# A change to a kernel

A Trainium2 kernel in Tile for eight cores. Each change is traced through the code before it is run; then its result is given, and at the end why.

## The inputs

From the reference program:

~~~python
D_MODEL = 1024
BATCH = 1
SEQ = 512
DEPTH = 1
HEAD_DIM = 64
FOX_HEADS = 8
SB_HEADS = 8
FOX_WIDTH = FOX_HEADS * HEAD_DIM
SB_WIDTH = SB_HEADS * HEAD_DIM
MIX_WIDTH = FOX_WIDTH + SB_WIDTH
IN_COLS = 3 * FOX_WIDTH + FOX_HEADS + 3 * SB_WIDTH
Q_BLOCK = 128
FORGET_BIAS_INIT = 3.0
N_EXPERTS = 32
TOP_K = 4
D_FF = D_MODEL
SWIGLU_LIMIT = 7.0
SWIGLU_ALPHA = 1.702
EXPERT_BLOCK = 128
NORM_EPS = 1e-5
kernel_name = "hybrid_fox_stickbreak_moe_layer"
_drawn_inputs = setup_float32
def setup_float32(seed: int = 0) -> dict:
    key = jax.random.key(0)
    ks = jax.random.split(key, 16)
    f32 = jnp.float32
    nrm = lambda k, shp, s: jax.random.normal(k, shp, f32) * s
    return {
        "x": nrm(ks[0], (BATCH, SEQ, D_MODEL), 1.0),
        "attn_norm_g": 1.0 + nrm(ks[1], (D_MODEL,), 0.02),
        "w_in": nrm(ks[2], (D_MODEL, IN_COLS), D_MODEL ** -0.5),
        "b_forget": FORGET_BIAS_INIT + nrm(ks[3], (FOX_HEADS,), 0.1),
        "fox_out_g": 1.0 + nrm(ks[4], (FOX_WIDTH,), 0.02),
        "sb_out_g": 1.0 + nrm(ks[5], (SB_WIDTH,), 0.02),
        "w_out": nrm(ks[6], (MIX_WIDTH, D_MODEL), MIX_WIDTH ** -0.5),
        "ffn_norm_g": 1.0 + nrm(ks[7], (D_MODEL,), 0.02),
        "w_router": nrm(ks[8], (D_MODEL, N_EXPERTS), D_MODEL ** -0.5),
        "b_router": nrm(ks[9], (N_EXPERTS,), 0.01),
        "w_gate_up": nrm(ks[10], (N_EXPERTS, D_MODEL, 2 * D_FF), D_MODEL ** -0.5),
        "b_gate_up": nrm(ks[11], (N_EXPERTS, 2 * D_FF), 0.01),
        "w_down": nrm(ks[12], (N_EXPERTS, D_FF, D_MODEL), D_FF ** -0.5),
        "b_down": nrm(ks[13], (N_EXPERTS, D_MODEL), 0.01),
        "final_norm_g": 1.0 + nrm(ks[14], (D_MODEL,), 0.02),
    }
def setup_float32(seed=0):
    import zlib
    import numpy as np
    out = dict(_drawn_inputs(seed))
    spreads = {}
    factors = {'b_gate_up': 8.0, 'b_down': 8.0, 'final_norm_g': 2.881}
    for name, (base, spread) in spreads.items():
        noise = np.random.default_rng([zlib.crc32(name.encode()), seed]).standard_normal(out[name].shape)
        drawn = base * np.exp(spread * noise) if base else spread * noise
        out[name] = __import__('jax').numpy.asarray(drawn.astype(out[name].dtype))
    for name, factor in factors.items():
        out[name] = (out[name] * factor).astype(out[name].dtype)
    return out
def setup_inputs():
    return {k: jnp.asarray(v).astype(jnp.bfloat16) for k, v in setup_float32(0).items()}
~~~

## The kernel

This version passes the check below. Lines that stand in the diff are not repeated here, as marked.

~~~python
# ... lines 1 to 6 stand in the diff
D = 1024
S = 512
KT = 8
C = 128
NE = 4
# ... lines 12 to 18 stand in the diff
    return {
        "b_forget": (CORES,),
        "w_gate_up": (CORES, None, None),
# ... lines 22 to 27 stand in the diff
    x = ins["x"]
    pid = nc.partition_id()
    def copy(eng, o, i):
        if eng == "a":
            nc.scalar.copy(o, i)
        else:
            nc.vector.tensor_copy(o, i)
    with (
        tc.sbuf_pool(name="pers", bufs=1) as pers,
        tc.sbuf_pool(name="ring", bufs=RING) as ring,
        tc.psum_pool(name="ps", bufs=2) as ps,
    ):
        def psum(tag, shape, dt=F32, name=None):
            return ps.tile(shape, dt, tag=tag, name=name or f"ps_{tag}")
        def const(name, n, base_val, fill, op, base, cm, step, dt=BF16):
            t = pers.tile([128, n], dt, name=name)
            nc.gpsimd.memset(t[:], base_val)
            nc.gpsimd.affine_select(
                out=t[:], in_=t[:], compare_op=op, fill=fill, base=base,
                pattern=[[step, n]], channel_multiplier=cm,
# ... lines 48 to 89 stand in the diff
        wr = pers.tile([128, KT, 32], BF16, name="wr")
        bd = pers.tile([32, D], BF16, name="bd")
# ... lines 92 to 308 stand in the diff
            h2T = at.tile([128, KT, 64], F32, name="h2T")
            nc.vector.tensor_copy(h2T[:], htp[:])
            lgp = psum("C", [64, 32], name="lgp")
            for kt in range(KT):
                nc.tensor.matmul(lgp[:], h2T[:, kt, :], wrf[:, kt, :], start=kt == 0, stop=kt == KT - 1)
            lg = at.tile([64, 32], F32, name="lg")
            nc.vector.tensor_tensor(lg[:], lgp[:], br[:], ALU.add)
            t8 = at.tile([64, 8], F32, name="t8")
# ... lines 317 to 322 stand in the diff
            mr = at.tile([64, 32], F32, name="mr")
# ... lines 324 to 331 stand in the diff
            nc.vector.reciprocal(gs[:], gs[:])
            nc.vector.tensor_scalar(gt[:], gt[:], gs[:], None, ALU.mult)
            nc.vector.tensor_copy(pay[:, D:D + 32], gt[:])
            nc.vector.tensor_tensor(pay[:, D + 32:D + 64], gt[:], pay[:, D:D + 32], ALU.subtract)
            with tc.collective(replica_groups=GROUPS, shared_outs=[h2all[:]], sems=1) as cc:
                (s0,) = cc.sems
                inc = cc.remote_dma_broadcast_einops(
                    h2all[:], pay[:], remote_sem=s0, repeat="R (i j) d -> S (R j) i d", sizes={"i": 4, "j": 16})
                cc.wait_inc(s0, inc, acquire=[h2all[:]])
            gtp = psum("C", [32, 64], BF16, name="gtp")
            nc.tensor.transpose(gtp[:], pay[:, D:D + 32], ident[0:64, 0:64])
            gT = at.tile([32, 64], BF16, name="gT")
            nc.vector.tensor_copy(gT[:], gtp[:])
            for hf in range(2):
# ... lines 346 to 351 stand in the diff
            ghl = mo.tile([128, 4, 2, NE], BF16, name="ghl")
            nc.vector.tensor_copy(
                ghl[:], h2all[:, :, D:D + 64].rearrange("p i (h e) -> p i h e", h=2)[:, :, :, bass.ds(pid * NE, NE)])
# ... lines 355 to 361 stand in the diff
            slot = mo.tile([128, 4, NE], F32, name="slot")
            nc.vector.scalar_tensor_tensor(slot[:], rk[:], 1.0, mk[:], ALU.add, ALU.mult)
            nc.vector.tensor_scalar(slot[:], slot[:], -1.0, None, ALU.add)
            recv = [mo.tile([128, 4, D], BF16, name=f"recv{k}") for k in range(2)]
            send = mo.tile([128, 4, D], BF16, name="send")
            ys = []
            pts = []
            def combine(es, k):
                with tc.collective(replica_groups=GROUPS, shared_outs=[recv[k][:]], sems=4) as cc:
                    for i in range(4):
                        for hf in range(2):
                            op = psum("D", [128, 512], name="sc")
                            for m, e in enumerate(es):
                                nc.tensor.matmul(op[:], pts[e][:, i * 128:(i + 1) * 128],
                                                 ys[e][:, hf * 512:(hf + 1) * 512],
                                                 start=m == 0, stop=m == len(es) - 1)
                            copy("v" if hf else "a", send[:, i, hf * 512:(hf + 1) * 512], op[:])
                    incs = []
                    for i in range(4):
                        incs.append(cc.remote_dma_broadcast_einops(
                            recv[k][:, i, :], send[:, i, :], remote_sem=cc.sems[i], rearrange="R (S j) d -> S (R j) d"))
                    for i in range(4):
                        cc.wait_inc(cc.sems[i], incs[i], acquire=[recv[k][:, i, :]])
# ... lines 385 to 391 stand in the diff
                    for d4 in range(4):
                        dt = hf * 4 + d4
                        for i in range(4):
                            nc.tensor.matmul(xp[:, d4, :], h2all[:, i, dt * 128:(dt + 1) * 128], oh[:, i, :],
                                             start=i == 0, stop=i == 3)
                    copy("v" if hf else "a", xT[:, hf * 4:hf * 4 + 4, :], xp[:])
                gsp = psum("D", [C, 2], name="gsp")
                for i in range(4):
                    nc.tensor.matmul(gsp[:], oh[:, i, :], ghl[:, i, :, e], start=i == 0, stop=i == 3)
                gsl = mo.tile([C, 1], F32, tag="gsl", bufs=2, name="gsl")
                nc.vector.tensor_reduce(gsl[:], gsp[:], AX.X, ALU.add)
                nc.vector.tensor_scalar(gsl[:], gsl[:], 1.0 / 1.702, None, ALU.mult)
                ptp = psum("D", [C, 4, 128], BF16, name="ptp2")
                for i in range(4):
                    nc.tensor.transpose(ptp[:, i, :], oh[:, i, :], ident[:])
                pt = mo.tile([C, S], BF16, name=f"pt{e}")
                copy("a", pt[:], ptp[:].rearrange("p a b -> p (a b)"))
                pts.append(pt)
                acts = mo.tile([128, 8, C], BF16, tag="acts", bufs=2, name="acts")
                for f in range(8):
                    wt = gu_t[e][f]
                    gp = psum("B", [128, 2, C], name="gp")
                    for gu in range(2):
                        for kt in range(KT):
                            nc.tensor.matmul(gp[:, gu, :], wt[:, kt, gu:256:2], xT[:, kt, :],
                                             start=kt == 0, stop=kt == KT - 1)
                    ix = e * 8 + f
                    gg = mo.tile([128, C], BF16, tag="gg", bufs=3, name="gg")
                    nc.vector.tensor_scalar(gg[:], gp[:, 0, :], bgT[:, ix:ix + 1], 7.0, ALU.add, ALU.min)
                    uu = mo.tile([128, C], BF16, tag="uu", bufs=3, name="uu")
                    nc.vector.tensor_scalar(uu[:], gp[:, 1, :], buT[:, ix:ix + 1], 8.0, ALU.add, ALU.min)
                    sg = mo.tile([128, C], BF16, tag="sg", bufs=3, name="sg")
                    nc.scalar.activation(sg[:], gg[:], ACT.Silu, scale=1.702)
                    nc.vector.scalar_tensor_tensor(acts[:, f, :], uu[:], -6.0, sg[:], ALU.max, ALU.mult)
                y = mo.tile([C, D], BF16, name=f"y{e}")
                yps = [psum("C", [C, 512], name="yp0"), psum("C", [C, 512], name="yp1")]
                for f in range(8):
                    for hf in range(2):
                        nc.tensor.matmul(yps[hf][:], acts[:, f, :],
                                         dn_t[e][f // 2][:, f % 2, hf * 512:(hf + 1) * 512],
                                         start=f == 0, stop=f == 7)
                nc.scalar.activation(y[:, 0:512], yps[0][:], ACT.Copy, scale=gsl[:])
                nc.vector.tensor_scalar(y[:, 512:1024], yps[1][:], gsl[:], None, ALU.mult)
                ys.append(y)
                if e == 2:
                    combine([0, 1, 2], 0)
                if e == 3:
                    combine([3], 1)
            acc = [psum("A", [64, 512], name="acc0"), psum("A", [64, 512], name="acc1")]
            n = 0
            for k in range(2):
                for i in range(4):
                    for hf in range(2):
                        nc.tensor.matmul(acc[hf][:], sel[:, i, :], recv[k][:, i, hf * 512:(hf + 1) * 512],
                                         start=n == 0, stop=n == 7)
                    n += 1
            for hf in range(2):
                nc.vector.tensor_tensor(x1[:, hf * 512:(hf + 1) * 512], acc[hf][:], x1[:, hf * 512:(hf + 1) * 512], ALU.add)
# ... lines 450 to 456 stand in the diff
            with tc.collective(replica_groups=GROUPS, shared_outs=[fin[:]], sems=1) as cc:
                (s0,) = cc.sems
                inc = cc.remote_dma_broadcast_einops(fin[:], res[:], remote_sem=s0, repeat="R p d -> S p R d")
                cc.wait_inc(s0, inc, acquire=[fin[:]])
            for i in range(4):
                nc.sync.dma_start(
                    out=out[0, i * 128:(i + 1) * 128, :].rearrange("(r j) d -> j r d", j=16),
                    in_=fin[i * 16:(i + 1) * 16, :, :])
~~~

## The check

Each version is built for the chip and then run in the instruction-level simulator with its race detector on. The run must end, and the outputs must be finite and agree with the reference within bounds. A version can fail by a data race, a semaphore race, a deadlock, NaN or inf, wrong values, a read of memory that it has not written, or a refusal by the build. The simulator fills memory that was never written with NaN and refuses most reads of bytes that still belong to an earlier tile. Tile gives a tile its slot at its first write; tiles of one tag take their slots in the order in which the code first writes them, while other ready work may be reordered; a deadlock over slots is found when the kernel is built. The race detector takes semaphore waits and drains, with what follows from them, as order. Queue order serves between TensorE's matmuls and transposes, except in the row-tile case below; on another engine it does not order a compute instruction's write after an earlier compute instruction's read, whatever the distance. It also counts as data races, when nothing orders them, two engines on one PSUM bank and 32-partition quadrant, reads included; two matmuls from different row tiles of one tiling mode into one bank and quadrant; and two Pool instructions in which different Q7 cores both read or both write the same 16 partitions, the cores being counted from each operand's start partition. A wait on an engine's compute instruction covers its earlier compute instructions. Most reads of SBUF or PSUM bytes last written under another tensor's name are refused, padding included.

## Change 1, to the kernel above

~~~diff
--- before.py
+++ after.py
@@ -1,6 +1,9 @@
+import ml_dtypes
+import numpy as np
 from concourse import bass, mybir
 F32 = mybir.dt.float32
 BF16 = mybir.dt.bfloat16
+F32R = mybir.dt.float32r
 ALU = mybir.AluOpType
 ACT = mybir.ActivationFunctionType
 AX = mybir.AxisListType
@@ -12,7 +15,9 @@
 EPS = 1e-5
 NEG = -1.0e30
 GROUPS = [list(range(8))]
-RING = 25
+RING = 22
+DEPTH = 3
+CT = 1410
 PAY = D + 64
 CORES = ("core_a", "core_b", "hbm")
 def input_shard_spec():
@@ -22,6 +27,22 @@
         "b_gate_up": (CORES, None),
         "w_down": (CORES, None, None),
     }
+def _const_table():
+    t = np.zeros((128, CT), np.float32)
+    p = np.arange(128)[:, None]
+    f = np.arange(128)[None, :]
+    t[:, 0:128] = np.where(f > p, NEG, 0.0)
+    t[:, 128:256] = np.where(p >= f, NEG, 0.0)
+    t[:, 256:384] = p < f
+    t[:, 384:512] = f
+    for i in range(4):
+        for j in range(16):
+            t[j::16, 512 + i * 64 + i * 16 + j] = 1.0
+    t[0:64, 768] = 1.0
+    t[64:128, 769] = 1.0
+    t[:, 770:1282] = p <= np.arange(512)[None, :]
+    t[:, 1282:1410] = -1.0 * (p >= f)
+    return t.astype(ml_dtypes.bfloat16)
 def kernel(tc, ins, outs):
     nc = tc.nc
     out = outs[0]
@@ -48,42 +69,21 @@
             )
             return t
         mhalf = pers.tile([128, 4], F32, name="mhalf")
+        def rsqrt(o, i, n, eps):
+            p, f = i.shape[0], i.shape[1]
+            nc.vector.tensor_scalar(o, i, 1.0 / n, eps, ALU.mult, ALU.add)
+            nc.gpsimd.tensor_tensor(o, o, mhalf[0:p, 0:f], ALU.pow)
+        vec = pers.tile([32, 128], BF16, name="vec")
+        nc.vector.memset(vec[:], 0.0)
+        ident = const("ident", 128, 0.0, 1.0, ALU.not_equal, 0, 1, -1)
         nc.gpsimd.memset(mhalf[:], -0.5)
-        def rsqrt(o, i, eps):
-            p, n = i.shape[0], i.shape[1]
-            nc.vector.tensor_scalar(o, i, eps, None, ALU.add)
-            nc.gpsimd.tensor_tensor(o, o, mhalf[0:p, 0:n], ALU.pow)
-        ident = const("ident", 128, 0.0, 1.0, ALU.not_equal, 0, 1, -1)
-        nident = const("nident", 128, 0.0, -1.0, ALU.not_equal, 0, 1, -1)
-        identf = const("identf", 128, 0.0, 1.0, ALU.not_equal, 0, 1, -1, F32)
-        mfox = const("mfox", 128, 0.0, NEG, ALU.is_ge, 0, 1, -1)
-        msb = const("msb", 128, 0.0, NEG, ALU.is_gt, 0, -1, 1)
-        m01 = const("m01", 128, 1.0, 0.0, ALU.is_gt, 0, -1, 1)
-        uext = const("uext", 512, 1.0, 0.0, ALU.is_ge, 0, -1, 1)
-        nl = const("nl", 128, -1.0, 0.0, ALU.is_ge, 0, 1, -1)
-        ust = const("ust", 128, 1.0, 0.0, ALU.is_gt, 0, -1, 1)
-        nones = pers.tile([128, 128], BF16, name="nones")
-        nc.gpsimd.memset(nones[:], -1.0)
-        ones = pers.tile([128, 128], BF16, name="ones")
-        nc.gpsimd.memset(ones[:], 1.0)
-        ind = pers.tile([128, 2], BF16, name="ind")
-        nc.gpsimd.memset(ind[:], 0.0)
-        nc.gpsimd.memset(ind[0:64, 0:1], 1.0)
-        nc.gpsimd.memset(ind[64:128, 1:2], 1.0)
-        iota = pers.tile([128, C], F32, name="iota")
-        nc.gpsimd.iota(iota[:], [[1, C]], base=0, channel_multiplier=0,
-                       allow_small_or_imprecise_dtypes=True)
-        sel = pers.tile([128, 4, 64], BF16, name="sel")
-        nc.gpsimd.memset(sel[:], 0.0)
-        for i in range(4):
-            for r in range(8):
-                nc.gpsimd.affine_select(
-                    out=sel[:, i, i * 16:(i + 1) * 16], in_=sel[:, i, i * 16:(i + 1) * 16],
-                    compare_op=ALU.not_equal, fill=1.0, base=-16 * r,
-                    pattern=[[-1, 16]], channel_multiplier=1,
-                )
-        vec = pers.tile([32, 128], BF16, name="vec")
-        nc.gpsimd.memset(vec[:], 0.0)
+        ctab = nc.inline_tensor(_const_table(), name="ctab")
+        ct = pers.tile([128, CT], BF16, name="ct")
+        mfox, msb = ct[:, 0:128], ct[:, 128:256]
+        ust, iotab = ct[:, 256:384], ct[:, 384:512]
+        sel = ct[:, 512:768].rearrange("p (i m) -> p i m", i=4)
+        ind = ct[:, 768:770]
+        xt = [None] * 4
         bgu = pers.tile([32, 256], BF16, name="bgu")
         bft = pers.tile([128, 1], BF16, name="bft")
         xo = pers.tile([64, D], BF16, name="xo")
@@ -92,217 +92,255 @@
         br = pers.tile([64, 32], BF16, name="br")
         g2b = pers.tile([64, D], BF16, name="g2b")
         gfb = pers.tile([64, D], BF16, name="gfb")
+        vecT = pers.tile([128, 32], F32, name="vecT")
+        bgT = pers.tile([128, 32], F32, name="bgT")
+        buT = pers.tile([128, 32], F32, name="buT")
+        ones = pers.tile([128, 128], BF16, name="ones")
+        identf = pers.tile([128, 128], F32, name="identf")
+        identr = pers.tile([128, 128], F32R, name="identr")
+        uext = pers.tile([128, 512], F32R, name="uext")
+        nl = pers.tile([128, 128], F32R, name="nl")
+        nones = pers.tile([128, 128], F32R, name="nones")
         h2all = pers.tile([128, 4, PAY], BF16, name="h2all")
-        y_send = pers.tile([128, 4, 128], BF16, name="y_send")
-        y_recv = pers.tile([16, 8, 4, 128], BF16, name="y_recv")
         pay = pers.tile([64, PAY], BF16, name="pay")
         x1 = pers.tile([64, D], F32, name="x1")
-        with tc.sbuf_pool(name="attn", bufs=1) as at:
-            w = at.tile([128, KT, 386], BF16, name="w")
+        wgu = ins["w_gate_up"]
+        wdn = ins["w_down"]
+        gu_t = [[None] * 8 for _ in range(NE)]
+        dn_t = [[None] * 4 for _ in range(NE)]
+        flight = []
+        def bulk(t_out, src):
+            d = nc.sync.dma_start(out=t_out, in_=src)
+            if len(flight) >= DEPTH:
+                tc.add_manual_dep(
+                    d.ins, flight[-DEPTH].ins.name,
+                    mybir.DependencyInfo(mybir.DependencyClass.Sync, mybir.DependencyReason.DATA),
+                    reason="bulk depth")
+            flight.append(d)
+        def chunk(e, c):
+            if c < 8:
+                t = ring.tile([128, 8, 256], BF16, tag="w", name=f"gu{e}_{c}")
+                bulk(t[:], wgu[e].rearrange("(kt p) c -> p kt c", p=128)[:, :, c * 256:(c + 1) * 256])
+                gu_t[e][c] = t
+            else:
+                f = c - 8
+                t = ring.tile([128, 2, D], BF16, tag="w", name=f"dn{e}_{f}")
+                bulk(t[:], wdn[e, f * 256:(f + 1) * 256, :].rearrange("(k p) c -> p k c", p=128))
+                dn_t[e][f] = t
+        def stream(e):
+            for c in range(12):
+                chunk(e, c)
+        a0 = tc.alloc_tile_pool(name="a0", bufs=1)
+        qT = a0.tile([128, S], F32R, name="qT")
+        kT = a0.tile([128, S], F32R, name="kT")
+        v = a0.tile([128, 4, 128], F32R, name="v")
+        spf = a0.tile([128, 4], F32R, name="spf")
+        rs4 = a0.tile([128, 4], F32, name="rs4")
+        nrs4 = a0.tile([128, 4], F32, name="nrs4")
+        rs4r = a0.tile([128, 4], F32R, name="rs4r")
+        rsb = a0.tile([128, S], F32, name="rsb")
+        nbf = a0.tile([128, 1], F32, name="nbf")
+        y_send = a0.tile([128, 4, 128], F32, name="y_send")
+        wo = []
+        with tc.sbuf_pool(name="a1", bufs=1) as at:
+            w = at.tile([128, KT, 386], BF16, name="wqkv")
+            wf = at.tile([128, KT, 386], F32R, name="wf")
             win = ins["w_in"]
             wv = win.rearrange("(kt p) c -> p kt c", p=128)
-            offs = [0, 1544, 512, 2056, 1024, 2568]
-            xt = []
             for i in range(4):
                 t = at.tile([128, D], BF16, name=f"xt{i}")
                 nc.sync.dma_start(out=t[:], in_=x[0, i * 128:(i + 1) * 128, :])
-                xt.append(t)
+                xt[i] = t
             nc.scalar.dma_start(out=vec[0:8, :], in_=ins["attn_norm_g"].rearrange("(a b) -> a b", b=128))
-            nc.scalar.dma_start(out=vec[8:16, 0:64], in_=ins["fox_out_g"].rearrange("(a b) -> a b", b=64))
-            nc.scalar.dma_start(out=vec[8:16, 64:128], in_=ins["sb_out_g"].rearrange("(a b) -> a b", b=64))
-            for n, o in enumerate(offs):
-                nc.sync.dma_start(out=w[:, :, n * 64:(n + 1) * 64], in_=wv[:, :, bass.ds(pid * 64 + o, 64)])
+            for n, o in enumerate([0, 1544, 512, 2056, 1024, 2568]):
+                (nc.scalar if n < 3 else nc.sync).dma_start(
+                    out=w[:, :, n * 64:(n + 1) * 64], in_=wv[:, :, bass.ds(pid * 64 + o, 64)])
             nc.sync.dma_start(out=w[:, :, 384:385], in_=wv[:, :, bass.ds(pid + 1536, 1)], allow_slow_non_contiguous=True)
-            nc.scalar.dma_start(out=bgu[:], in_=ins["b_gate_up"].rearrange("e (f c) -> (e f) c", c=256))
-            nc.scalar.dma_start(out=bft[:], in_=ins["b_forget"][None, :].to_broadcast([128, 1]))
-            for i in range(4):
-                nc.scalar.dma_start(out=xo[i * 16:(i + 1) * 16, :], in_=x[0, bass.ds(pid * 16 + i * 128, 16), :])
-            wgu = ins["w_gate_up"]
-            wdn = ins["w_down"]
-            gu_t = [[None] * 8 for _ in range(NE)]
-            dn_t = [[None] * 4 for _ in range(NE)]
-            def stream(e):
-                for f in range(8):
-                    t = ring.tile([128, 8, 256], BF16, tag="w", name=f"gu{e}_{f}")
-                    nc.sync.dma_start(
-                        out=t[:],
-                        in_=wgu[e].rearrange("(kt p) c -> p kt c", p=128)[:, :, f * 256:(f + 1) * 256],
-                    )
-                    gu_t[e][f] = t
-                for f in range(4):
-                    t = ring.tile([128, 2, D], BF16, tag="w", name=f"dn{e}_{f}")
-                    nc.sync.dma_start(
-                        out=t[:],
-                        in_=wdn[e, f * 256:(f + 1) * 256, :].rearrange("(k p) c -> p k c", p=128),
-                    )
-                    dn_t[e][f] = t
-            wo = []
+            nc.vector.memset(w[:, :, 385:386], 0.0)
+            nc.sync.dma_start(out=ct[:], in_=ctab[:, 0:CT])
+            nc.sync.dma_start(out=bft[:], in_=ins["b_forget"][None, :].to_broadcast([128, 1]))
+            nc.sync.dma_start(out=vec[8:16, 0:64], in_=ins["fox_out_g"].rearrange("(a b) -> a b", b=64))
+            nc.sync.dma_start(out=vec[8:16, 64:128], in_=ins["sb_out_g"].rearrange("(a b) -> a b", b=64))
             for c in range(4):
                 t = ring.tile([128, 2, D], BF16, tag="w", name=f"wo{c}")
                 for b in range(2):
-                    nc.sync.dma_start(out=t[b * 64:(b + 1) * 64], in_=ins["w_out"][b * 512 + c * 128:b * 512 + (c + 1) * 128].rearrange("(r p) d -> p r d", p=64))
+                    bulk(t[b * 64:(b + 1) * 64], ins["w_out"][b * 512 + c * 128:b * 512 + (c + 1) * 128].rearrange("(r p) d -> p r d", p=64))
                 wo.append(t)
-            nc.scalar.dma_start(out=wr[:], in_=ins["w_router"].rearrange("(kt p) e -> p kt e", p=128))
-            nc.scalar.dma_start(out=bd[:], in_=ins["b_down"][:, :])
-            nc.scalar.dma_start(out=br[:], in_=ins["b_router"][None, :].to_broadcast([64, 32]))
-            nc.scalar.dma_start(out=g2b[:], in_=ins["ffn_norm_g"][None, :].to_broadcast([64, D]))
-            nc.scalar.dma_start(out=gfb[:], in_=ins["final_norm_g"][None, :].to_broadcast([64, D]))
-            stream(0)
+            for i in range(4):
+                nc.sync.dma_start(out=xo[i * 16:(i + 1) * 16, :], in_=x[0, bass.ds(pid * 16 + i * 128, 16), :])
+            chunk(0, 0)
+            nc.sync.dma_start(out=wr[:], in_=ins["w_router"].rearrange("(kt p) e -> p kt e", p=128))
+            nc.sync.dma_start(out=br[:], in_=ins["b_router"][None, :].to_broadcast([64, 32]))
+            chunk(0, 1)
+            nc.sync.dma_start(out=bgu[:], in_=ins["b_gate_up"].rearrange("e (f c) -> (e f) c", c=256))
+            nc.sync.dma_start(out=bd[:], in_=ins["b_down"][:, :])
+            chunk(0, 2)
+            nc.sync.dma_start(out=g2b[:], in_=ins["ffn_norm_g"][None, :].to_broadcast([64, D]))
+            nc.sync.dma_start(out=gfb[:], in_=ins["final_norm_g"][None, :].to_broadcast([64, D]))
+            for c in range(3, 12):
+                chunk(0, c)
             stream(1)
-            for gb_ in (g2b, gfb):
-                nc.gpsimd.tensor_scalar(gb_[:], gb_[:], 32.0, None, ALU.mult)
-            vp = psum("A", [128, 32], BF16)
-            nc.tensor.transpose(vp[:], vec[:], ident[0:32, 0:32])
-            vecT = pers.tile([128, 32], F32, name="vecT")
-            nc.vector.tensor_copy(vecT[:, 0:8], vp[:, 0:8])
-            nc.vector.tensor_scalar(vecT[:, 8:16], vp[:, 8:16], float(512 ** 0.5), None, ALU.mult)
-            bgp = psum("A", [128, 2, 32], BF16)
-            nc.tensor.transpose(bgp[:, 0, :], bgu[:, 0:256:2], ident[0:32, 0:32])
-            nc.tensor.transpose(bgp[:, 1, :], bgu[:, 1:256:2], ident[0:32, 0:32])
-            bgT = pers.tile([128, 32], F32, name="bgT")
-            buT = pers.tile([128, 32], F32, name="buT")
-            nc.vector.tensor_copy(bgT[:], bgp[:, 0, :])
-            nc.vector.tensor_scalar(buT[:], bgp[:, 1, :], 1.0, None, ALU.add)
-            nbf = pers.tile([128, 1], F32, name="nbf")
-            nc.vector.tensor_scalar(nbf[:], bft[:], -1.0, None, ALU.mult)
-            hT = at.tile([128, KT, S], BF16, name="hT")
+            vp = psum("A", [128, 8], BF16)
+            nc.tensor.transpose(vp[:], vec[0:8, :], ident[0:8, 0:8])
+            nc.vector.tensor_copy(vecT[:, 0:8], vp[:])
+            xT = at.tile([128, KT, S], F32R, name="xT")
             junk = at.tile([128, D], BF16, name="junk")
-            for kt in range(KT):
-                nc.vector.tensor_scalar(w[:, kt, 0:385], w[:, kt, 0:385], vecT[:, kt:kt + 1], None, ALU.mult)
             for i in range(4):
                 ss = at.tile([128, 1], F32, name=f"ss{i}")
                 nc.scalar.activation(junk[:], xt[i][:], ACT.Square, accum_out=ss[:])
-                rs = at.tile([128, 1], F32, name=f"rs{i}")
-                rsqrt(rs[:], ss[:], D * EPS)
-                nc.vector.tensor_scalar(xt[i][:], xt[i][:], rs[:], 32.0, ALU.mult, ALU.mult)
+                rsqrt(rs4[:, i:i + 1], ss[:], D, EPS)
                 tp = psum("A", [128, KT, 128], BF16)
                 for kt in range(KT):
                     nc.tensor.transpose(tp[:, kt, :], xt[i][:, kt * 128:(kt + 1) * 128], ident[:])
-                copy("v" if i % 2 else "a", hT[:, :, i * 128:(i + 1) * 128], tp[:])
-            qT = at.tile([128, S], BF16, name="qT")
-            kT = at.tile([128, S], BF16, name="kT")
+                nc.vector.tensor_copy(xT[:, :, i * 128:(i + 1) * 128], tp[:])
+            for kt in range(KT):
+                if kt % 2:
+                    nc.scalar.activation(wf[:, kt, :], w[:, kt, :], ACT.Copy, scale=vecT[:, kt:kt + 1])
+                else:
+                    nc.gpsimd.tensor_scalar(wf[:, kt, :], w[:, kt, :], vecT[:, kt:kt + 1], None, ALU.mult)
+            nc.gpsimd.tensor_copy(identr[:], ident[:])
+            nc.gpsimd.tensor_copy(identf[:], ident[:])
+            nc.gpsimd.memset(ones[:], 1.0)
+            nc.gpsimd.tensor_copy(uext[:], ct[:, 770:1282])
+            nc.gpsimd.tensor_copy(nl[:], ct[:, 1282:1410])
+            nc.gpsimd.tensor_scalar(nones[:], ones[:], -1.0, None, ALU.mult)
+            nc.vector.tensor_scalar(nbf[:], bft[:], -1.0, None, ALU.mult)
+            nc.vector.tensor_copy(rs4r[:], rs4[:])
+            nc.vector.tensor_scalar(nrs4[:], rs4[:], -1.0, None, ALU.mult)
             qp = psum("B", [128, S])
             for kt in range(KT):
-                nc.tensor.matmul(qp[:], w[:, kt, 0:128], hT[:, kt, :], start=kt == 0, stop=kt == KT - 1)
-            nc.scalar.activation(qT[:], qp[:], ACT.Copy, scale=0.125)
+                nc.tensor.matmul(qp[:], wf[:, kt, 0:128], xT[:, kt, :], start=kt == 0, stop=kt == KT - 1)
+            rsp = psum("A", [128, S])
+            for i in range(4):
+                nc.tensor.matmul(rsp[:, i * 128:(i + 1) * 128], rs4r[:, i:i + 1].to_broadcast([128, 128]), identr[:],
+                                 start=True, stop=True)
+            nc.scalar.copy(rsb[:], rsp[:])
+            nc.vector.scalar_tensor_tensor(qT[:], qp[:], 0.125, rsb[:], ALU.mult, ALU.mult)
             kp = psum("B", [128, S])
             for kt in range(KT):
-                nc.tensor.matmul(kp[:], w[:, kt, 128:256], hT[:, kt, :], start=kt == 0, stop=kt == KT - 1)
-            nc.vector.tensor_copy(kT[:], kp[:])
-            v = at.tile([128, 4, 128], BF16, name="v")
-            spf = at.tile([128, 4], F32, name="spf")
-            for i in range(4):
-                vps = psum("C", [128, 129])
+                nc.tensor.matmul(kp[:], wf[:, kt, 128:256], xT[:, kt, :], start=kt == 0, stop=kt == KT - 1)
+            nc.vector.tensor_tensor(kT[:], kp[:], rsb[:], ALU.mult)
+            for i in range(4):
+                vps = psum("C", [128, 130])
                 for kt in range(KT):
-                    nc.tensor.matmul(vps[:], hT[:, kt, i * 128:(i + 1) * 128], w[:, kt, 256:385],
+                    nc.tensor.matmul(vps[:], xT[:, kt, i * 128:(i + 1) * 128], wf[:, kt, 256:386],
                                      start=kt == 0, stop=kt == KT - 1)
-                nc.vector.tensor_copy(v[:, i, :], vps[:, 0:128])
-                nc.scalar.activation(spf[:, i:i + 1], vps[:, 128:129], ACT.Softplus, bias=nbf[:], scale=-1.0)
-            spl = at.tile([128, 2, 4], BF16, name="spl")
-            nc.vector.tensor_copy(spl[:, 0, :], spf[:])
-            nc.vector.tensor_tensor(spl[:, 1, :], spf[:], spl[:, 0, :], ALU.subtract)
-            cps = psum("A", [128, S])
-            n = 0
-            for i in range(4):
-                for hl in range(2):
-                    nc.tensor.matmul(cps[:, i * 128:], spl[:, hl, i:i + 1].to_broadcast([128, 128]),
-                                     uext[:, 0:S - i * 128], start=n == 0, stop=n == 7)
-                    n += 1
-            cb = at.tile([128, S], F32, name="cb")
-            nc.scalar.copy(cb[:], cps[:])
+                nc.scalar.activation(spf[:, i:i + 1], vps[:, 128:129], ACT.Softplus, bias=nbf[:], scale=nrs4[:, i:i + 1])
+                nc.vector.tensor_scalar(v[:, i, :], vps[:, 0:128], rs4[:, i:i + 1], None, ALU.mult)
+        a2 = tc.alloc_tile_pool(name="a2", bufs=1, reuse_waits="tile")
+        y_recv = a2.tile([16, 8, 4, 128], F32, name="y_recv")
+        wof = a2.tile([128, 8, D], F32R, name="wof")
+        yn = a2.tile([128, 8, 128], F32R, name="yn")
+        for r in range(8):
+            nc.gpsimd.tensor_copy(wof[:, r, :], wo[r // 2][:, r % 2, :])
+        nc.gpsimd.memset(yn[:].bitcast(F32), 0.0)
+        with tc.sbuf_pool(name="a3", bufs=1, reuse_waits="tile") as at:
             zps = []
             sps = []
             for kb in range(4):
                 z = psum("B" if kb < 2 else "C", [128, S - kb * 128], name=f"z{kb}")
                 nc.tensor.matmul(z[:], kT[64:128, kb * 128:(kb + 1) * 128], qT[64:128, kb * 128:],
-                                 start=True, stop=True)
-                sp = at.tile([128, S - kb * 128], F32, name=f"sp{kb}")
+                                 start=True, stop=False)
+                nc.tensor.matmul(z[:, 0:128], ident[:], msb, start=False, stop=True)
+                sp = at.tile([128, S - kb * 128], F32R, name=f"sp{kb}")
                 nc.scalar.activation(sp[:], z[:], ACT.Softplus)
-                hi = at.tile([128, S - kb * 128], BF16, name=f"hi{kb}")
-                lo = at.tile([128, S - kb * 128], BF16, name=f"lo{kb}")
-                nc.vector.tensor_tensor(sp[:, 0:128], sp[:, 0:128], m01[:], ALU.mult)
-                nc.vector.tensor_copy(hi[:], sp[:])
-                nc.vector.tensor_tensor(lo[:], sp[:], hi[:], ALU.subtract)
                 zps.append(z)
-                sps.append((hi, lo))
-            aT = []
-            for kb in range(4):
-                z = zps[kb]
-                for k2 in range(kb, 4):
-                    o = (k2 - kb) * 128
-                    nc.tensor.matmul(z[:, o:], nl[:] if k2 == kb else nones[:], sps[k2][0][:],
-                                     start=False, stop=True, skip_group_check=True)
-                nc.tensor.matmul(z[:], nident[:], sps[kb][1][:], start=False, stop=True, skip_group_check=True)
-                nc.tensor.matmul(z[:, 0:128], ident[:], msb[:], start=False, stop=True, skip_group_check=True)
-                a = at.tile([128, S - kb * 128], BF16, name=f"aT{kb}")
-                nc.scalar.activation(a[:], z[:], ACT.Exp)
-                aT.append(a)
-            for i in range(4):
+                sps.append(sp)
+            cps = psum("A", [128, S])
+            for i in range(4):
+                nc.tensor.matmul(cps[:, i * 128:], spf[:, i:i + 1].to_broadcast([128, 128]),
+                                 uext[:, 0:S - i * 128], start=i == 0, stop=i == 3)
+            cb = at.tile([128, S], F32, name="cb")
+            nc.vector.tensor_copy(cb[:], cps[:])
+            aT = [None] * 4
+            def fox(i):
                 n = (i + 1) * 128
                 sp_ = psum("D", [128, S], name="sfox")
                 nc.tensor.matmul(sp_[:, 0:n], qT[0:64, i * 128:n], kT[0:64, 0:n], start=True, stop=False)
-                nc.tensor.matmul(sp_[:, i * 128:n], ident[:], mfox[:], start=False, stop=True)
+                nc.tensor.matmul(sp_[:, i * 128:n], ident[:], mfox, start=False, stop=True)
                 L = at.tile([128, S], F32, tag="L", bufs=2, name="L")
                 mx = at.tile([128, 1], F32, tag="mx", bufs=2, name="mx")
                 nc.vector.tensor_tensor(L[:, 0:n], sp_[:, 0:n], cb[:, 0:n], ALU.add)
                 nc.vector.tensor_reduce(mx[:], L[:, 0:n], AX.X, ALU.max, negate=True)
-                P = at.tile([128, S], BF16, tag="P", bufs=2, name="P")
+                P = at.tile([128, S], F32, tag="P", bufs=2, name="P")
                 den = at.tile([128, 1], F32, tag="den", bufs=2, name="den")
                 nc.scalar.activation(P[:, 0:n], L[:, 0:n], ACT.Exp, bias=mx[:], accum_out=den[:])
                 rd = at.tile([128, 1], F32, tag="rd", bufs=2, name="rd")
                 nc.vector.reciprocal(rd[:], den[:])
-                ptp = psum("A", [128, 4, 128], BF16, name="ptp")
+                ptp = psum("A", [128, 4, 128], F32, name="ptp")
                 for kb in range(i + 1):
-                    nc.tensor.transpose(ptp[:, kb, :], P[:, kb * 128:(kb + 1) * 128], ident[:])
-                PT = at.tile([128, 4, 128], BF16, tag="PT", bufs=2, name="PT")
+                    nc.tensor.transpose(ptp[:, kb, :], P[:, kb * 128:(kb + 1) * 128], identf[:])
+                PT = at.tile([128, 4, 128], F32R, tag="PT", bufs=2, name="PT")
                 nc.vector.tensor_copy(PT[:, 0:i + 1, :], ptp[:, 0:i + 1, :])
                 yp = psum("A", [128, 64], name="yfox")
                 for kb in range(i + 1):
                     nc.tensor.matmul(yp[:], PT[:, kb, :], v[:, kb, 0:64], start=kb == 0, stop=kb == i)
                 nc.vector.tensor_scalar(y_send[:, i, 0:64], yp[:], rd[:], None, ALU.mult)
+            def suffix(kb):
+                z = zps[kb]
+                for k2 in range(kb, 4):
+                    o = (k2 - kb) * 128
+                    nc.tensor.matmul(z[:, o:], nl[:] if k2 == kb else nones[:], sps[k2][:],
+                                     start=False, stop=True, skip_group_check=True)
+                a = at.tile([128, S - kb * 128], F32R, name=f"aT{kb}")
+                nc.scalar.activation(a[:], z[:], ACT.Exp)
+                aT[kb] = a
+            def sby(i):
                 ysb = psum("D", [128, 64], name="ysb")
                 for kb in range(i + 1):
                     o = (i - kb) * 128
                     nc.tensor.matmul(ysb[:], aT[kb][:, o:o + 128], v[:, kb, 64:128], start=kb == 0, stop=kb == i)
                 nc.vector.tensor_copy(y_send[:, i, 64:128], ysb[:])
+            for i in range(4):
+                fox(i)
+                suffix(i)
+                sby(i)
             with tc.collective(replica_groups=GROUPS, shared_outs=[y_recv[:]], sems=1) as cc:
                 (s0,) = cc.sems
                 inc = cc.remote_dma_broadcast_einops(
                     y_recv[:], y_send[:], remote_sem=s0, rearrange="R (S j) i d -> S j R i d")
                 cc.wait_inc(s0, inc, acquire=[y_recv[:]])
-            ytp = psum("A", [128, 8, 64], BF16, name="ytp")
+        with tc.sbuf_pool(name="a4", bufs=1, reuse_waits="tile") as at:
+            vp2 = psum("C", [128, 16], BF16, name="vp2")
+            nc.tensor.transpose(vp2[:], vec[0:16, :], ident[0:16, 0:16])
+            nc.vector.tensor_copy(vecT[:, 8:16], vp2[:, 8:16])
+            bgp = psum("C", [128, 2, 32], BF16, name="bgp")
+            nc.tensor.transpose(bgp[:, 0, :], bgu[:, 0:256:2], ident[0:32, 0:32])
+            nc.tensor.transpose(bgp[:, 1, :], bgu[:, 1:256:2], ident[0:32, 0:32])
+            nc.vector.tensor_copy(bgT[:], bgp[:, 0, :])
+            nc.vector.tensor_scalar(buT[:], bgp[:, 1, :], 1.0, None, ALU.add)
+            wrf = at.tile([128, KT, 32], F32, name="wrf")
+            nc.gpsimd.tensor_copy(wrf[:], wr[:])
+            ytp = psum("A", [128, 8, 64], F32, name="ytp")
             for r in range(8):
                 for i in range(4):
-                    nc.tensor.transpose(ytp[:, r, i * 16:(i + 1) * 16], y_recv[:, r, i, :], ident[0:16, 0:16])
+                    nc.tensor.transpose(ytp[:, r, i * 16:(i + 1) * 16], y_recv[:, r, i, :], identf[0:16, 0:16])
             ysq = at.tile([128, 8, 64], BF16, name="ysq")
             nc.scalar.activation(ysq[:], ytp[:], ACT.Square)
             yg = at.tile([128, 8, 64], F32, name="yg")
             nc.vector.tensor_tensor(yg[:], ytp[:], vecT[:, 8:16].unsqueeze(2).to_broadcast([128, 8, 64]), ALU.mult)
             ssp = psum("A", [64, 2], name="ssp")
             for r in range(8):
-                nc.tensor.matmul(ssp[:], ysq[:, r, :], ind[:], start=r == 0, stop=r == 7)
+                nc.tensor.matmul(ssp[:], ysq[:, r, :], ind, start=r == 0, stop=r == 7)
             rsy = at.tile([64, 2], F32, name="rsy")
-            rsqrt(rsy[:], ssp[:], 512 * EPS)
-            rse = at.tile([64, 2, 64], F32, name="rse")
+            rsqrt(rsy[:], ssp[:], 512, EPS)
+            rse = at.tile([64, 2, 64], F32R, name="rse")
             nc.vector.tensor_copy(rse[:], rsy[:].unsqueeze(2).to_broadcast([64, 2, 64]))
-            rsb = psum("A", [128, 64], name="rsb")
-            nc.tensor.matmul(rsb[:], rse[:].rearrange("p a b -> p (a b)"), identf[0:64, 0:64], start=True, stop=True)
-            yn = at.tile([128, 8, 64], BF16, name="yn")
-            nc.vector.tensor_tensor(yn[:], yg[:], rsb[:].unsqueeze(1).to_broadcast([128, 8, 64]), ALU.mult)
+            rsb2 = psum("A", [128, 64], name="rsb2")
+            nc.tensor.matmul(rsb2[:], rse[:].rearrange("p a b -> p (a b)"), identr[0:64, 0:64], start=True, stop=True)
+            nc.vector.tensor_tensor(yn[:, :, 0:64], yg[:], rsb2[:].unsqueeze(1).to_broadcast([128, 8, 64]), ALU.mult)
             for hf in range(2):
-                op = psum("B", [64, 512], name="op")
+                op = psum("B", [128, 512], name="op")
                 for r in range(8):
-                    nc.tensor.matmul(op[:], yn[:, r, :], wo[r // 2][:, r % 2, hf * 512:(hf + 1) * 512], start=r == 0, stop=r == 7)
-                nc.vector.tensor_tensor(x1[:, hf * 512:(hf + 1) * 512], op[:], xo[:, hf * 512:(hf + 1) * 512], ALU.add)
+                    nc.tensor.matmul(op[:], yn[:, r, :], wof[:, r, hf * 512:(hf + 1) * 512], start=r == 0, stop=r == 7)
+                nc.vector.tensor_tensor(x1[:, hf * 512:(hf + 1) * 512], op[0:64, :], xo[:, hf * 512:(hf + 1) * 512], ALU.add)
             j2 = at.tile([64, D], BF16, name="j2")
             ss2 = at.tile([64, 1], F32, name="ss2")
             nc.scalar.activation(j2[:], x1[:], ACT.Square, accum_out=ss2[:])
-            rsqrt(ss2[:], ss2[:], D * EPS)
+            rsqrt(ss2[:], ss2[:], D, EPS)
             h2f = at.tile([64, D], F32, name="h2f")
             nc.vector.scalar_tensor_tensor(h2f[:], x1[:], ss2[:], g2b[:], ALU.mult, ALU.mult)
             nc.scalar.copy(pay[:, 0:D], h2f[:])
-            wrf = at.tile([128, KT, 32], F32, name="wrf")
-            nc.vector.tensor_copy(wrf[:], wr[:])
             htp = psum("C", [128, KT, 64], name="htp")
             for kt in range(KT):
                 nc.tensor.transpose(htp[:, kt, :], h2f[:, kt * 128:(kt + 1) * 128], identf[0:64, 0:64])
@@ -317,6 +355,8 @@
             nc.vector.max(t8[:], lg[:])
             nmx = at.tile([64, 1], F32, name="nmx")
             nc.vector.tensor_scalar(nmx[:], t8[:, 0:1], -1.0, None, ALU.mult)
+            ex = at.tile([64, 32], F32, name="ex")
+            nc.scalar.activation(ex[:], lg[:], ACT.Exp, bias=nmx[:])
             v8 = at.tile([64, 8], F32, name="v8")
             nc.vector.memset(v8[:], -3.0e38)
             nc.vector.tensor_copy(v8[:, 0:4], t8[:, 0:4])
@@ -324,8 +364,6 @@
             nc.vector.match_replace(mr[:], v8[:], lg[:], -2.0e38)
             msk = at.tile([64, 32], F32, name="msk")
             nc.vector.tensor_tensor(msk[:], mr[:], lg[:], ALU.not_equal)
-            ex = at.tile([64, 32], F32, name="ex")
-            nc.scalar.activation(ex[:], lg[:], ACT.Exp, bias=nmx[:])
             gt = at.tile([64, 32], F32, name="gt")
             gs = at.tile([64, 1], F32, name="gs")
             nc.vector.scalar_tensor_tensor(gt[:], ex[:], 1.0, msk[:], ALU.mult, ALU.mult, accum_out=gs[:])
@@ -346,6 +384,8 @@
                 op = psum("B", [64, 512], name="op")
                 nc.tensor.matmul(op[:], gT[:], bd[:, hf * 512:(hf + 1) * 512], start=True, stop=True)
                 nc.vector.tensor_tensor(x1[:, hf * 512:(hf + 1) * 512], op[:], x1[:, hf * 512:(hf + 1) * 512], ALU.add)
+        a2.release()
+        a0.release()
         stream(2)
         stream(3)
         with tc.sbuf_pool(name="moe", bufs=1, reuse_waits="tile") as mo:
@@ -355,7 +395,7 @@
             mk = mo.tile([128, 4, NE], BF16, name="mk")
             nc.vector.tensor_scalar(mk[:], ghl[:, :, 0, :], 0.0, None, ALU.is_gt)
             rk = psum("A", [128, 4, NE], name="rk")
-            nc.tensor.matmul(rk[:], ust[:], mk[:], start=True, stop=False)
+            nc.tensor.matmul(rk[:], ust, mk[:], start=True, stop=False)
             for i in range(3):
                 nc.tensor.matmul(rk[:, i + 1:, :], ones[:], mk[:, i:i + 1, :].to_broadcast([128, 3 - i, NE]),
                                  start=False, stop=i == 2)
@@ -385,7 +425,7 @@
             for e in range(NE):
                 oh = mo.tile([128, 4, C], BF16, tag="oh", bufs=2, name="oh")
                 for i in range(4):
-                    nc.vector.tensor_scalar(oh[:, i, :], iota[:], slot[:, i, e:e + 1], None, ALU.is_equal)
+                    nc.vector.tensor_scalar(oh[:, i, :], iotab, slot[:, i, e:e + 1], None, ALU.is_equal)
                 xT = mo.tile([128, KT, C], BF16, tag="xT", bufs=2, name="xT")
                 for hf in range(2):
                     xp = psum("A", [128, 4, C], name="xp")
@@ -450,7 +490,7 @@
             j3 = mo.tile([64, D], BF16, name="j3")
             ss3 = mo.tile([64, 1], F32, name="ss3")
             nc.scalar.activation(j3[:], x1[:], ACT.Square, accum_out=ss3[:])
-            rsqrt(ss3[:], ss3[:], D * EPS)
+            rsqrt(ss3[:], ss3[:], D, EPS)
             res = mo.tile([64, D], BF16, name="res")
             nc.vector.scalar_tensor_tensor(res[:], x1[:], ss3[:], gfb[:], ALU.mult, ALU.mult)
             fin = mo.tile([64, 8, D], BF16, name="fin")
~~~

### Trace

1. The diff by hunk.
 - Head: adds `F32R`, `RING` 25→22, `DEPTH = 3`, `CT = 1410`.
 - `_const_table`: masks, iota, selectors and triangles become one bf16 table.
 - Constants: `rsqrt(o, i, n, eps)`, `vec` cleared on Vector, table in `ct`, views `mfox`, `msb`, `ust`, `iotab`, `sel`, `ind`.
 - Main hunk: `bulk` adds a DMA dependency. Pools a0 to a4 replace `attn`. Matmul operands become F32R, the RMS factor moves behind the projections, `wof` copies `wo`, and `y_send`/`y_recv` become F32.
 - Router: `ex` moves up. `a2.release()` and `a0.release()` precede the late streams.
 - MoE: `ust`, `iotab`, and the new `rsqrt` arguments.

2. Is the table what the selects built? `mfox` was kept where p−f≥0, and is now NEG where f>p. `msb` was kept where f−p>0, and is now NEG where p>=f. `ust` is p<f, `uext` is p<=f, and `nl` is −1 where p>=f. In `sel`, block i, column i*16+j takes rows j, j+16, ..., j+112, as the old eight values of r did. Its last column is 512+192+48+15=767, so `ind` starts clear at 768. The end is 1282+128=1410. Values 0 to 127 are exact in bf16, so `is_equal` against an integral `slot` is unchanged.

3. Do the norms agree? `rsqrt` now gives (sum/n+eps)^-0.5. The old forms carried 32 and sqrt(512) outside; `nc.gpsimd.tensor_scalar(gb_[:], gb_[:], 32.0` and the `512 ** 0.5` line are removed with them. Every caller passes D or 512. For q and k, `rsp[m,f]` = sum over p of rs[p]·ident[p,f] = rs[f], in token order, block by block. For v, the token is the partition, so `rs4[:, i:i+1]` is right. The gate is softplus(−rs·raw−b), with `nrs4` and `nbf`. All agree.

4. Who writes each new name first? `vp` reads only `vec[0:8, :]`, which follows the clear and its DMA; `vp2` reads rows 0:16, filled by three DMAs. Column 385 of `w` is cleared before `wf` copies 386 columns. `yn` is zeroed in all 128 columns, then 0:64 is filled, so the 128-column stationary read finds finite bytes. `identf`, `identr`, `uext`, `nl` and `nones` are written on GpSimd in a1. `ptp` and `PT` are read only up to block i, which has been written. Nothing unwritten appears.

5. Stick-breaking masks. Could −1e30 before Softplus spoil the sums? Masked entries give softplus 0, which replaces the removed `m01` product. Strictly causal entries keep z, and `ident` contributes 0·NEG=0 to them. For kb=0, k2=0 uses `nl` on columns 0:512, and k2=1..3 use `nones` from 128, 256, 384. For kb=3 only `nl` on 128 columns runs. The Exp then gives 0 on masked entries, so no inf arises. The first matmul of z starts the whole width, and the mask adds to 0:128 without `start`; per the Trainium skill's PSUM page, it accumulates there because the bits are set.

6. Banks. Four tags with two buffers are eight banks. z0, z1 hold B and z2, z3 hold C until each Exp; meanwhile fox uses D for scores and A for `cps`, `ptp`, `yfox`; `ysb` uses D. Nothing else asks for B or C before the a4 pool, by which time z is finished. `ptp` F32 [4,128] is 2048 bytes, as is `ytp` [8,64]; `tp` bf16 [8,128] is 2048. Each fits a bank. Within z and within `sfox`, the K=64 products at rows 64 or 0 meet full K=128 products in one bank, not another row tile of the same mode.

7. Space, in bytes with 32-byte padding. Ring: 22·4096=90112. `pers`: `mhalf` 32, `vec` 256, `ident` 256, `ct` 2848, `bgu` 512, `bft` 32, `xo` 2048, `wr` 512, `bd` 2048, `br` 64, `g2b`+`gfb` 4096, three [128,32] tiles 384, `ones` 256, two identities 1024, `uext` 2048, `nl`+`nones` 1024, `h2all` 8704, `pay` 2176, `x1` 4096: 32416. a0: five 2048 tiles and five of 32: 10400. a1: 6176+12352+8192+16384+2048+128=45280. a2: 16384+32768+4096=53248. a3: `sp` 5120, `cb` 2048, `L` 4096, `P` 4096, `PT` 4096, `aT` 5120, small 192: 24768. The peak is 90112+32416+10400+53248+24768=210944 against 224·1024−16384=212992. It fits by 2048.

8. Does the smaller ring lock? `wo` takes 4, and experts 0 and 1 take 24: 28 tiles on 22 slots. Six wait: four for `wo`, released by the `wof` copies, and two for `gu0_0` and `gu0_1`, released by expert 0's matmuls. Does anything that expert 0 needs stand behind those two? Its own 12 chunks are tiles 5 to 16, already placed, and `wr`, `bgu`, `bd`, `g2b`, `gfb` are issued before `stream(1)`. Tag order ties only later ring tiles. The last, tile 52, takes over tile 30, an expert 2 tile, which expert 2 frees before expert 3 finishes. `bulk` points backward three DMAs, so no cycle forms.

9. Does the F32 exchange land on a1's live bytes? `y_recv` lies in a2, over the space that a1 freed, and peers write it. It is listed in `shared_outs`, so its slot and the peers' readiness belong to the collective; `recv` and `fin` have the same form in a reused pool. Shapes: 128 partitions split as S·16 rows, 4·128 values each, giving [16,8,4,128]. This closes on Tile's release tracking.

10. Engine rules. GpSimd touches only SBUF; every operand of its new instructions starts at partition 0, so cores own the same 16 partitions throughout. The half-range memsets on `ind` are gone. `scalar_tensor_tensor` for `qT` has one PSUM tensor input, `qp`, with `rsb` in SBUF. F32R moving widths are 512, 384, 256, 130, 128 and 64, all even; 130 is the padded one. Paired operands share F32R or bf16, or F32 for the router's `h2T` and `wrf`, while `identf` meets F32 `P`, `y_recv` and `h2f`. One place is less plain: `nc.gpsimd.memset(yn[:].bitcast(F32), 0.0)` writes F32R bytes under an F32 view. The name is the same tile, and zero is the same in both types. The Trainium skill does not say whether F32R operands need a particular producer.

11. Pool order is last in, first out: a1 closes before a2, a3 and a4 close inside it, then a2, a0. `wof` is read before `a2.release()`. The moved `ex` needs only `lg` and `nmx`, written above it.

12. Weighing. No step ended in a failure. The riskiest new accesses are the F32 view of `yn`, covered by being the same tile, and the 2048-byte margin, which adds up. Two ring tiles now wait on expert 0, closed by its chunks being earlier. The forecast is a pass, with residual doubt about build checks on F32R.

Verdict before the run: it passes the check (chance of passing: 76 in 100).

### Result

The version passed the check.

## Why change 1 passed

A near version was refused by the build:

~~~text
ValueError: Not enough space for pool "a3" with 24.1875 kb per partition, max_allocated=0 in MemoryType.SB. There was 22.03125 kb per partition left
Pool allocated at kernel.py:265
~~~

From that version to this one:

~~~diff
--- before.py
+++ after.py
@@ -16,5 +16,5 @@
 NEG = -1.0e30
 GROUPS = [list(range(8))]
-RING = 23
+RING = 22
 DEPTH = 3
 CT = 1410
~~~

The tightest place is SBUF while `ring`, `pers`, `a0`, `a2` and `a3` are open together. The 224 KiB per partition that the Trainium skill's SBUF page gives, less its 16 KiB DMA scratch, is 212992 bytes. The printed tiles of the first four add to 90112 + 32416 + 10400 + 53248 = 186176 bytes, and `a3` needs 24768.

`RING = 22` keeps it right. The near version has `RING = 23`, one more 4096-byte slot of tag `w`. Its message asks 24.1875 KiB (24768 bytes) for `a3` and finds 22.03125 KiB (22560 bytes), short by 2208. Dropping one slot gives 26656 bytes, so `a3` fits with 1888 to spare. The rule, that a pool must fit what is left per partition, comes from the message.

The smaller ring must still not lock. `wo` and experts 0 and 1 make 28 tiles on 22 slots. The six that wait take the slots of `wo`, freed by the `wof` copies, and of `gu0_0` and `gu0_1`, freed by expert 0's matmuls. Expert 0's twelve tiles come earlier in tag order, and the build found no cycle.

The near version was stopped by the build, so its run is not run. The chip is not run either.

The trace in hindsight. The forecast was right. Step 7 decided it, by adding the pools in bytes; its 24768 for `a3` equals the message's figure. Its margin is false: "It fits by 2048", repeated in step 12 as "the 2048-byte margin". The message plus one 4096-byte slot gives 26656 − 24768 = 1888. The tile sums recount; 160 bytes are not explained by the printed tiles. Step 9 rested on a guess about Tile's release tracking and the collective; the pass settles that for the simulator only. The pass also settles step 10's doubt about the F32 view of `yn` and the F32R operands, as far as build and simulator go. Step 8's slot count recounts.

To carry over. When a change widens tiles and keeps several pools open together, add every open pool in bytes with 32-byte padding at the peak, and check that a ring cut to make room still frees a slot for each waiting tile.
